# A change to a kernel

A Trainium2 kernel in raw Bass. Each change is traced through the code before it is run; then its result is given, and at the end why.

## The inputs

From the reference program:

~~~python
D_MODEL = 1024
BATCH = 1
SEQ = 512
DEPTH = 2
GRID_W = 64
CTX_LEN = 256
EPS = 1e-6
LRU_WIDTH = D_MODEL // 2
LRU_BLOCKS = 8
LRU_BLOCK_W = LRU_WIDTH // LRU_BLOCKS
LRU_C = 8.0
CONV_W = 4
CONV_LEFT = 2
ATT_HEADS = 4
ATT_DH = 64
ATT_DV = 2 * ATT_DH
ATT_QK_W = ATT_HEADS * 2 * ATT_DH
ATT_WIDTH = ATT_HEADS * ATT_DV
Q_BLOCK = 128
ROPE_BASE = 10000.0
EVEN_IN = 2 * LRU_WIDTH + 2 * ATT_QK_W + ATT_WIDTH
EVEN_MIX = LRU_WIDTH + ATT_WIDTH
S5_GROUP = 16
S5_GROUPS = D_MODEL // S5_GROUP
S5_STATE = 64
S5_CHUNK = 128
N_EXPERTS = 64
TOP_K = 6
D_EXPERT = 256
ROUTED_SCALE = 2.5
MOE_BLOCK = 128
kernel_name = 'hybrid_rglru_diffattn_s5_moe_prefix_dit'
~~~

The reference program's inputs, by name, type and shape:

~~~text
x: float32 [1, 512, 1024]
c: float32 [1, 1024]
ctx: float32 [1, 256, 1024]
c_ctx: float32 [1024]
mod_w: float32 [2, 1024, 6144]
mod_b: float32 [2, 6144]
norm1_g: float32 [2, 1024]
norm2_g: float32 [2, 1024]
ar_w_in: float32 [1, 1024, 2560]
ar_w_out: float32 [1, 1024, 1024]
lru_conv_w: float32 [1, 4, 512]
lru_conv_b: float32 [1, 512]
lru_lam: float32 [1, 2, 512]
lru_r_w: float32 [1, 2, 8, 64, 64]
lru_r_b: float32 [1, 2, 512]
lru_i_w: float32 [1, 2, 8, 64, 64]
lru_i_b: float32 [1, 2, 512]
attn_q_g: float32 [1, 64]
attn_k_g: float32 [1, 64]
attn_lam_q1: float32 [1, 64]
attn_lam_k1: float32 [1, 64]
attn_lam_q2: float32 [1, 64]
attn_lam_k2: float32 [1, 64]
attn_subln_g: float32 [1, 128]
s5_a_re: float32 [1, 2, 64, 64]
s5_a_im: float32 [1, 2, 64, 64]
s5_log_step: float32 [1, 2, 64, 64]
s5_b_re: float32 [1, 2, 64, 64, 16]
s5_b_im: float32 [1, 2, 64, 64, 16]
s5_c_re: float32 [1, 2, 64, 16, 64]
s5_c_im: float32 [1, 2, 64, 16, 64]
s5_d: float32 [1, 1024]
s5_glu_w: float32 [1, 1024, 2048]
s5_glu_b: float32 [1, 2048]
router_w: float32 [2, 1024, 64]
router_bias: float32 [2, 64]
exp_w_gate: float32 [2, 64, 1024, 256]
exp_w_up: float32 [2, 64, 1024, 256]
exp_w_down: float32 [2, 64, 256, 1024]
sh_w_gate: float32 [2, 1024, 256]
sh_w_up: float32 [2, 1024, 256]
sh_w_down: float32 [2, 256, 1024]
~~~

## The kernel

This version passes the check below. Parts that the changes do not touch are left out, as marked.

~~~python
import math
from contextlib import ExitStack
import numpy as np
import concourse.bass as bass
from concourse import mybir
F32, BF16, I32, U32 = mybir.dt.float32, mybir.dt.bfloat16, mybir.dt.int32, mybir.dt.uint32
ALU = mybir.AluOpType
ACT = mybir.ActivationFunctionType
AX = mybir.AxisListType
P = 128
D = 1024
KD = D // P
# ... lines 13 to 27 left out
    def wait(self):
        self.eng.wait_ge(self.sem, self.n)
# ... lines 30 to 45 left out
def mixer0(nc, io, st):
    x, QK, ident, modc = st['x'], st['rows'], st['ident'], st['modc']
    ctx = ExitStack()
    with nc.cleanup_on_exit(), ctx:
# ... lines 50 to 65 left out
        R, I, A, T = (RIAT[:, j] for j in range(4))
# ... lines 67 to 99 left out
        S = {n: sem(n) for n in names.split()}
# ... lines 101 to 103 left out
        UNITS = [(t, h) for t in range(NT0) for h in range(NH)]
# ... lines 105 to 116 left out
        def _(sp):
# ... lines 118 to 147 left out
        def _(pool):
# ... lines 149 to 153 left out
        def _(act):
# ... lines 155 to 224 left out
            def exps(u):
                t, _ = UNITS[u]
# ... lines 227 to 237 left out
            for u, (t, _) in enumerate(UNITS):
# ... lines 239 to 252 left out
        def _(dve):
# ... lines 254 to 435 left out
        def _(pe):
# ... lines 437 to 600 left out
def moe_blocks(nc, io, st, layer, n_tok, ctx_tiles):
# ... lines 602 to 615 left out
    with nc.cleanup_on_exit(), ctx:
# ... lines 617 to 631 left out
        idf = [sb(f"idf{s}", [P, 1]) for s in "wn"]
# ... lines 633 to 657 left out
        zero, hot, thresh, above, nblk, cumb, le, own, prior, cnt, rw, rbias, iota_e, top, item, first, tabf = carve(
            slots[0][1], (D, NT * NE * TOP_K, 2 * NE * NT, 2 * NE * NT, 2 * NE, 2 * NE, 2 * NE, NE, NE, NE, KD * NE, NE, NE,
                          8 * NT, 1, 2, 8))
# ... lines 661 to 672 left out
        ss = sb("ss", [P, NT])
# ... lines 674 to 704 left out
        S = [{n: sem(f"{n}_{s}") for n in
# ... lines 706 to 733 left out
        def _(sp):
# ... lines 735 to 821 left out
        def _(pool):
# ... lines 823 to 908 left out
                pool.wait_ge(gathered[0][b], (nw + (6 - b)) // 3 * 16)
                pool.wait_ge(gathered[1][b], (nn + (6 - b)) // 3 * 16)
            pool.sem_inc(R['added'], 1)
        @block.scalar
        def _(act):
            def evac_wide(b, half):
                act.activation(xT_w[b % 2][:, 4 * half:4 * half + 4, :], pT_w.rearrange("p (k c) -> p k c", c=P),
                               ACT.Copy).then_inc(W['xT_done'], 1)
            def evac_narrow(b):
                act.activation(xT_n[b % 2], pT_n.rearrange("p (k c) -> p k c", c=P), ACT.Copy).then_inc(N['xT_done'], 1)
            for t in range(NT):
                if t:
                    act.wait_ge(R['sq_done'], t)
                act.activation(junk, x[:, t, :], ACT.Square, accum_out=ss[:, t:t + 1]).then_inc(R['sq_done'], 1)
            act.wait_ge(R['var_done'], 1)
            act.activation(ss[:], ss[:], ACT.Sqrt).then_inc(R['sqrt_done'], 1)
            for t in range(NT):
                for half in range(2):
                    act.wait_ge(R['trans_done'], 2 * t + half + 1)
                    act.activation(hT[:, 4 * half:4 * half + 4, t * P:(t + 1) * P],
                                   pT[:, half].rearrange("p (k c) -> p k c", c=P), ACT.Copy).then_inc(R['hT_done'], 1)
            act.wait_ge(R['logit_done'], NT)
            act.activation(aff, pL[:, 0:NT * NE].rearrange("p (t e) -> p t e", e=NE), ACT.Sigmoid).then_inc(R['aff_done'], 1)
            for t in range(NT):
                act.wait_ge(R['sh_gu'], t + 1)
                if t >= 2:
                    act.wait_ge(R['sh_hid_done'], t - 1)
                act.activation(sh_sil[:, t % 2], pGU[t % 2][:, 0, :], ACT.Silu).then_inc(R['sh_silu'], 1)
            def shared_turned(t):
                act.wait_ge(R['sh_hidT_mm'], t + 1)
                if t >= 2:
                    act.wait_ge(R['sh_y_mm'], 2 * (t - 1))
                act.activation(sh_hidT[:, t % 2], pHTs[t % 2], ACT.Copy).then_inc(R['sh_hidT_done'], 1)
            def store_start(t):
                act.wait_ge(R['init'], t + 1)
                act.dma_start(accs[0][t * P:(t + 1) * P, :], x[:, t, :]).then_inc(init_out[t], 16)
            rows = {'w0': [0, 0], 'w1': [0, 1], 'n': [0, None]}
            shared_turned(0)
            for t in range(NT):
                if t + 1 < NT:
                    shared_turned(t + 1)
                if t >= 2:
                    act.wait_ge(R['init'], t - 1)
                for n in range(2):
                    act.wait_ge(R['sh_y_mm'], 2 * t + n + 1)
                    act.activation(ysh[t % 2][:, n * 512:(n + 1) * 512], pY[:, n * 512:(n + 1) * 512], ACT.Copy).then_inc(R['sh_y_done'], 1)
                if t:
                    store_start(t - 1)
                for what in LEAD[NT - PICKED + t]:
                    if what == 'pick':
                        continue
                    b, half = rows[what]
                    if half is None:
                        act.wait_ge(N['xT_mm'], b + 1)
                        evac_narrow(b)
                    else:
                        act.wait_ge(W['xT_mm'], 2 * b + half + 1)
                        evac_wide(b, half)
                    rows[what][0] += 1
            def silu_wide(i, q, b):
                act.wait_ge(W['gu_mm'], i + 1 + WIDE_RING)
                act.wait_ge(W['hid_done'], i + 1)
                act.activation(hsil_w, pGU_w[:, 0, :], ACT.Silu).then_inc(W['silu_done'], 1)
            def silu_narrow(i, q, b):
                act.wait_ge(N['gu_mm'], i + 1 + NARROW_RING)
                act.wait_ge(N['hid_done'], i + 1)
                act.activation(hsil_n, pGU_n[:, b % 2, 0, :], ACT.Silu).then_inc(N['silu_done'], 1)
            def rest_wide(i, q, b):
                for half in range(2):
                    act.wait_ge(W['xT_mm'], i * 2 + 5 + half)
                    evac_wide(b, half)
            def rest_narrow(i, q, b):
                act.wait_ge(N['xT_mm'], i + 3)
                evac_narrow(b)
            store_start(NT - 1)
            act.wait_ge(R['tab_in'], 16)
            trips(act, count(act, 0), count(act, 1),
                  ((0, silu_wide, 0), (1, silu_narrow, 0), (0, rest_wide, 0), (1, rest_narrow, 0)))
        @block.vector
        def _(dve):
# ... lines 989 to 994 stand in the diff
                                              op0=ALU.add, op1=ALU.mult))
            gains(0)
            dve.wait_ge(R['sq_done'], NT)
            done(dve.tensor_scalar(ss[:], ss[:], 1.0 / D, EPS, ALU.mult, ALU.add))
            done.wait()
            dve.reciprocal(ss[:], ss[:]).then_inc(R['var_done'], 1)
            dve.wait_ge(R['sqrt_done'], 1)
            for t in range(NT):
                s = 1 if t >= NT - ctx_tiles else 0
                if ctx_tiles and t == NT - ctx_tiles:
                    gains(1)
                    done.wait()
                if t:
                    dve.wait_ge(R['h_done'], t)
                done(dve.scalar_tensor_tensor(out=junk, in0=x[:, t, :], scalar=ss[:, t:t + 1],
                                              in1=scale[:, s, :], op0=ALU.mult, op1=ALU.mult))
                done.wait()
                dve.tensor_tensor(x_rows(h[:, t, :]), by_feature(junk), by_feature(shift[:, s, :]),
                                  ALU.add).then_inc(R['h_done'], 1)
            def shared_hidden(t):
                dve.wait_ge(R['sh_silu'], t + 1)
                dve.tensor_tensor(sh_hid[:, t], sh_sil[:, t % 2], pGU[t % 2][:, 1, :], ALU.mult).then_inc(R['sh_hid_done'], 1)
            dve.wait_ge(R['consts'], 12)
            dve.wait_ge(R['rest_in'], 64)
            dve.wait_ge(R['aff_done'], 1)
            done(dve.tensor_tensor(sel, aff, rbias.rearrange("p (o e) -> p o e", o=1).to_broadcast([P, NT, NE]), ALU.add))
            done.wait()
            for t in range(NT):
                done(dve.max(top[:, t, :], sel[:, t, :]))
            done.wait()
            for t in range(NT):
                done(dve.max_index(topi[:, t, :], top[:, t, :], sel[:, t, :]))
            done.wait()
            done(dve.tensor_copy(topf, topi))
            done.wait()
            for t in range(NT):
                done(dve.tensor_tensor(
                    hot[:, t], iota_e.rearrange("p (e o) -> p e o", o=1).to_broadcast([P, NE, TOP_K]),
                    topf[:, t:t + 1, 0:TOP_K].to_broadcast([P, NE, TOP_K]), ALU.is_equal))
            done.wait()
            done(dve.tensor_reduce(mask, hot, AX.X, ALU.add))
            done.wait()
            dve.tensor_copy(maskb, mask).then_inc(R['mask_done'], 1)
            shared_hidden(0)
            done(dve.tensor_tensor(gate, aff, mask, ALU.mult))
            done.wait()
            done(dve.tensor_reduce(gsum, gate, AX.X, ALU.add))
            done.wait()
            done(dve.reciprocal(gsum, gsum))
            done.wait()
            done(dve.scalar_tensor_tensor(out=gate, in0=gate, scalar=ROUTED_SCALE,
                                          in1=gsum.rearrange("p (t o) -> p t o", o=1).to_broadcast([P, NT, NE]),
                                          op0=ALU.mult, op1=ALU.mult))
            shared_hidden(1)
            dve.wait_ge(R['rank_mm'], 1)
            done(dve.tensor_copy(cnt, pL[:, NT * NE:NT * NE + NE]))
            done(dve.scalar_tensor_tensor(out=rank[:], in0=pL[:, 0:NT * NE].rearrange("p (t e) -> p t e", e=NE),
                                          scalar=1.0, in1=mask, op0=ALU.add, op1=ALU.mult))
            done.wait()
            done(dve.tensor_tensor(above, cnt.rearrange("p (a e t) -> p a e t", a=1, t=1).to_broadcast([P, 2, NE, NT]),
                                   thresh, ALU.is_gt))
            done(dve.tensor_scalar_add(rank[:], rank[:], -1.0))
            done.wait()
            done(dve.tensor_reduce(nblk, above, AX.X, ALU.add))
            done.wait()
            done(dve.tensor_tensor(nblk[:, 1], nblk[:, 1], nblk[:, 0], ALU.subtract))
            done.wait()
            for kind in range(2):
                done(dve.tensor_tensor_scan(cumb[:, kind], nblk[:, kind], nblk[:, kind], 0.0, ALU.add, ALU.bypass))
            done.wait()
            done(dve.tensor_scalar(le, cumb, item[:, 0:1], None, ALU.is_le))
            for kind in range(2):
                done(dve.tensor_copy(tabf[:, 4 * kind + 2:4 * kind + 3], cumb[:, kind, NE - 1:NE]))
                done(dve.tensor_tensor(tabf[:, 4 * kind + 3:4 * kind + 4], cumb[:, 0, NE - 1:NE], cumb[:, 1, NE - 1:NE], ALU.max))
            done.wait()
            done(dve.tensor_reduce(first, le, AX.X, ALU.add))
            done(dve.tensor_tensor(prior, le[:, 0], nblk[:, 0], ALU.mult))
            done.wait()
            done(dve.tensor_scalar(first, first, float(NE - 1), None, ALU.min))
            done(dve.tensor_reduce(tabf[:, 1:2], prior, AX.X, ALU.add))
# ... lines 1075 to 1108 left out
            def tokens(kind, i, b):
                dve.wait_ge(S[kind]['idx_mm'], i + 1)
                dve.tensor_reduce(gslot[kind][b][:], pI[:, kind, 2:5], AX.X, ALU.add).then_inc(S[kind]['gate_sum'], 1)
                dve.tensor_reduce(idf[kind][:], pI[:, kind, 0:2], AX.X, ALU.add).then_inc(S[kind]['id_sum'], 1)
                dve.wait_ge(S[kind]['gate_sum'], i + 1)
                dve.wait_ge(S[kind]['id_sum'], i + 1)
                if streams > 1:
                    dve.tensor_scalar(late_row[kind][b][:], idf[kind][:], float(LAT - BIG), None, ALU.is_ge)\
                       .then_inc(S[kind]['row_in'], 1)
                if kind:
                    dve.tensor_scalar(idx[1][b][:], idf[1][:], 2.0, row_base[:, 0:1], ALU.mult, ALU.add)\
                       .then_inc(N['idx_done'], 1)
                else:
                    dve.tensor_scalar_add(idx[0][b][:], idf[0][:], float(BIG)).then_inc(W['idx_done'], 1)
# ... lines 1123 to 1210 left out
        def _(pe):
# ... lines 1212 to 1385 left out
SG, SI, SP_, SL = 64, 16, 64, 8
# ... lines 1387 to 1409 left out
def prepare(nc, io, st):
    x, rows, ident, modc, cT = (st[name] for name in ('x', 'rows', 'ident', 'modc', 'cT'))
    ctx = ExitStack()
    with nc.cleanup_on_exit(), ctx:
# ... lines 1414 to 1425 left out
        ss = sb("ss", [P, NT0])
# ... lines 1427 to 1452 left out
        S = {n: sem(n) for n in names.split()}
# ... lines 1454 to 1472 left out
        def _(sp):
# ... lines 1474 to 1499 left out
        def _(pool):
# ... lines 1501 to 1515 left out
        def _(act):
# ... lines 1517 to 1535 left out
            for kind, n in ORDER:
                if kind == 'tile':
# ... lines 1538 to 1550 left out
                    if n == THREE - 1:
                        for t in range(NT0):
                            act.wait_ge(S['x_in'], 16 * NT0)
                            act.activation(rows[:, t, :], x[:, t, :], ACT.Square, accum_out=ss[:, t:t + 1]).then_inc(S['sq_done'], 1)
                    continue
                if n == NB - 1:
                    act.wait_ge(S['var_done'], 1)
                    act.activation(ss[:], ss[:], ACT.Sqrt).then_inc(S['sd_done'], 1)
# ... lines 1559 to 1591 left out
        def _(dve):
# ... lines 1593 to 1683 left out
            for b in range(NB):
                h = b % 2
                if b == 6:
                    dve.wait_ge(S['sq_done'], NT0)
                    done(dve.tensor_scalar(ss[:], ss[:], 1.0 / D, EPS, ALU.mult, ALU.add))
                    done.wait()
                    dve.reciprocal(ss[:], ss[:]).then_inc(S['var_done'], 1)
# ... lines 1691 to 1722 left out
            for t in range(NT0):
                dve.tensor_scalar(rows[:, t, :], x[:, t, :], ss[:, t:t + 1], None, ALU.mult).then_inc(S['rows_done'], 1)
        @block.tensor
        def _(pe):
# ... lines 1727 to 1790 left out
def s5_mixer(nc, io, st):
    NCL, NCC = 64, 32
    NCK = NCL + NCC
# ... lines 1794 to 1796 left out
    with nc.cleanup_on_exit(), ctx:
# ... lines 1798 to 1826 left out
        ss = sb("ss", [NCK, SL])
# ... lines 1828 to 1839 left out
        S = {n: sem(n) for n in names.split()}
# ... lines 1841 to 1853 left out
        def _(sp):
# ... lines 1855 to 1903 left out
        def _(pool):
# ... lines 1905 to 1922 left out
        def _(act):
            for s in range(SL):
# ... lines 1925 to 1927 left out
                act.activation(UV[0:NCK, 0:D], X[:, s, :], ACT.Square,
                               accum_out=ss[:, s:s + 1]).then_inc(S['sq_done'], 1)
            act.wait_ge(S['var_done'], 1)
            act.activation(ss[:], ss[:], ACT.Sqrt).then_inc(S['sd_done'], 1)
# ... lines 1932 to 1975 left out
        def _(dve):
            done = Counter(dve, S['chain'])
            for _ in range(20):
# ... lines 1979 to 2002 left out
            done(dve.tensor_scalar(ss[:], ss[:], 1.0 / D, EPS, ALU.mult, ALU.add))
            done.wait()
            dve.reciprocal(ss[:], ss[:]).then_inc(S['var_done'], 1)
            dve.wait_ge(S['sd_done'], 1)
            dve.wait_ge(S['x_sum'], SL)
            for s in range(SL):
                dve.tensor_scalar(Xn[:, :, s, :], X[:, s, :].rearrange("p (g j) -> p g j", j=SI), ss[:, s:s + 1], None,
# ... lines 2010 to 2097 left out
        def _(pe):
# ... lines 2099 to 2231 left out
~~~

## The check

Each version is built for the chip and then run in the instruction-level simulator with its race detector on. The run must end, and the outputs must be finite and agree with the reference within bounds. A version can fail by a data race, a semaphore race, a deadlock, NaN or inf, wrong values, a read of memory that it has not written, or a refusal by the build. The simulator fills memory that was never written with NaN and refuses most reads of bytes that still belong to an earlier tile. The race detector takes semaphore waits and drains, with what follows from them, as order. Queue order serves between TensorE's matmuls and transposes, except in the row-tile case below; on another engine it does not order a compute instruction's write after an earlier compute instruction's read, whatever the distance. It also counts as data races, when nothing orders them, two engines on one PSUM bank and 32-partition quadrant, reads included; two matmuls from different row tiles of one tiling mode into one bank and quadrant; and two Pool instructions in which different Q7 cores both read or both write the same 16 partitions, the cores being counted from each operand's start partition. A wait on an engine's compute instruction covers its earlier compute instructions. Most reads of SBUF or PSUM bytes last written under another tensor's name are refused, padding included.

## Change 1, to the kernel above

~~~diff
--- before.py
+++ after.py
@@ -989,6 +989,9 @@
             done = Counter(dve, R['chain'])
             dve.memset(row_base[0:64], 2.0 * BIG).then_inc(R['consts'], 1)
             dve.memset(row_base[64:P], 2.0 * BIG + 1.0).then_inc(R['consts'], 1)
+            for _ in range(32):
+                done(dve.memset(ss[:, 0:1], 0.0))
+                done.wait()
             def gains(s):
                 dve.wait_ge(mod_in[s], 32 if s else 48)
                 done(dve.scalar_tensor_tensor(out=scale[:, s, :], in0=scale[:, s, :], scalar=1.0, in1=gain,
~~~

### Trace

1. The diff has one hunk, in `_(dve)` of `moe_blocks`. After the two `row_base` memsets and before `gains(0)`, it adds 32 trips of `done(dve.memset(ss[:, 0:1], 0.0))` followed by `done.wait()`. It touches SBUF tensor `ss` (`[P, NT]`, fp32 if `sb` defaults so), column 0, and the semaphore `R['chain']` through `done`. No PSUM bank, shape or allocation changes.

2. Legality. `ss[:, 0:1]` is a `[128, 1]` SBUF slice and the write is a VectorE memset of a constant. VectorE may write SBUF, and column 0 starts at the tensor's own start. The name `ss` is bound earlier by `ss = sb("ss", [P, NT])`. No space is added. This closes on the operand side.

3. The chain count. `done = Counter(dve, R['chain'])` is made just above. `wait` is `self.eng.wait_ge(self.sem, self.n)`. If each `done(...)` raises the semaphore and `n` by one, trip 0 waits for 1, trip 15 for 16, and trip 31 for 32. Later calls in `gains(0)` continue from 33 upward, since `n` moves with the semaphore. The body of `Counter.__call__` is left out, but every printed use in this `_(dve)` goes through the same object. Each wait needs only the memset directly before it on the same queue, so no cycle arises. The 32 memsets write the same bytes, and each is separated from the next by a completed wait, so they do not race with one another.

4. The `consts` increments. The two `row_base` memsets keep their `.then_inc(R['consts'], 1)`, and the new instructions do not touch `consts`. `dve.wait_ge(R['consts'], 12)` sees the same increments as before.

5. Who else writes `ss[:, 0]`? In `_(act)` of the same block, the first queued instruction comes from
`for t in range(NT): if t: act.wait_ge(R['sq_done'], t)` and
`act.activation(junk, x[:, t, :], ACT.Square, accum_out=ss[:, t:t + 1]).then_inc(R['sq_done'], 1)`.
At t = 0 the guard `if t` is false, so there is no wait. The instruction writes `ss[:, 0:1]` on all 128 partitions. At t = 1 the wait is `sq_done >= 1` and column 1 is written. A middle trip writes its own column t, and the last writes column NT-1. Only trip 0 meets the added writes.

6. Does anything order ScalarE's trip 0 after the 32 memsets? That needs a wait on the scalar queue for a semaphore that VectorE, or an engine that has waited for VectorE, raises after them. The first such wait in print is `act.wait_ge(R['var_done'], 1)`, which stands after the whole Square loop. The lines between `def _(act)` and that loop are printed in full and are only the helper definitions `evac_wide` and `evac_narrow`, which are not called there. No wait on `chain` or `consts` precedes trip 0. This direction is open.

7. Does anything order the memsets after trip 0? VectorE's first wait on the squares is `dve.wait_ge(R['sq_done'], NT)`, which follows `gains(0)` and hence the added loop. Inside the loop the only waits are on `R['chain']`, raised by VectorE's own memsets. The lines above the loop are the `Counter` and two memsets, with no wait. This direction is open too. The Trainium skill's overview says the engines run their own instruction streams in parallel and meet only through semaphores, so shared entry into the block puts neither write first.

8. Could the block's start help? At most it could order both engines after earlier work, but not against each other. The suspicion of step 5 therefore stands: two unordered writes to column 0 of `ss`, a write-after-write pair across engines.

9. Value effect. A memset landing after the Square's accumulator write leaves `ss[:, 0] = 0`. Then `dve.tensor_scalar(ss[:], ss[:], 1.0 / D, EPS, ...)` gives 1e-6, its reciprocal 1e6 and the Sqrt 1e3, so tile 0 of `h` would be scaled by 1000: finite but wrong. With 32 serial memsets each exposing its own fixed latency against one 1024-element Square, this ordering is plausible. It depends on timing, whereas the missing order does not.

10. Remaining neighbours. `gains(0)` begins with `dve.wait_ge(mod_in[s], 32 if s else 48)` and works on `scale` and `gain`, apart from `ss`. The later reads of `ss` by VectorE follow `sq_done >= NT`, and the chain waits have covered the memsets. ScalarE's Sqrt follows `var_done`. These close.

11. Weighing. The unordered pair of writes to `ss[:, 0:1]`, by VectorE's memsets and ScalarE's Square at t = 0, exists on every schedule and lies at the start of the block. Wrong values are a secondary consequence that depends on timing. No deadlock or build refusal was found. The forecast is a data race on `ss`, reported at the first call of `moe_blocks`.

Verdict before the run: it fails with a data race (chance of passing: 3 in 100).

### Result

The version failed with a data race.

~~~text
RaceCondition: Single-core race (core 0)
WRITE(ss_l0) without proper synchronization with prior op WRITE(ss_l0) which is Activation instruction #387, but this WRITE is only synchronized with Activation instructions through #386.
Prior Instruction I-5322 : ACT Activation out=[dt.float32@slotn0_l0_set+5120:[[6144, 128], [1, 1024]], dt.float32@ss_l0_set:[[6, 128], [1, 1]]] in=[dt.float32@x_set:[[6144, 128], [1, 1024]], 0, 1, 0] func=ActivationFunctionType.Square  update:S[sq_done_l0]++1
Current Instruction I-5764 : DVE Memset out=[dt.float32@ss_l0_set:[[6, 128], [1, 1]]] mode=Const constant=0  update:S[chain_l0]++1
~~~

## Trying a fix

Steps 5 to 7 found it: Activation #387 (I-5322) writes `ss_l0` column 0, and DVE memset I-5764 is synchronized only through #386. ScalarE must wait for all 32 `chain_l0` increments before its first Square, so that the sum of squares lands last.

~~~diff
--- before.py
+++ after.py
@@ -917,4 +917,5 @@
             def evac_narrow(b):
                 act.activation(xT_n[b % 2], pT_n.rearrange("p (k c) -> p k c", c=P), ACT.Copy).then_inc(N['xT_done'], 1)
+            act.wait_ge(R['chain'], 32)
             for t in range(NT):
                 if t:
~~~

The count reaches 32 only when the last memset has completed, so every memset precedes the Square at t = 0. VectorE itself waits for 32 before raising `chain` further, so later increments are ordered after the counted ones. The memsets wait on nothing from ScalarE, so no cycle arises. The remaining risk is the left-out `Counter` body, which likely starts at zero and steps by one, or another user of `chain`. Chance of passing: 93 in 100.

The patched version passed the check.

The run confirms that the race is gone and that no second fault appears in the check; the patched version was not run on a chip. The patch cures the fault and keeps all 32 memsets. It gives up the overlap of ScalarE's Square loop with them. The count of 32 rests on the left-out body of `Counter`, as the forecast says. A VectorE wait for the first Square instead would order the pair but let the memsets erase its sum.

## Why change 1 failed

The deciding rule is in the check: two engines' accesses to the same bytes, at least one of them a write, need an order by waits or drains. Before the change, `dve.wait_ge(R['sq_done'], NT)` stood before VectorE's first touch of `ss` and protected it.

A chip could be harmed: the Trainium skill's architecture overview calls unsynced concurrent access to the same memory a real hazard. A memset landing after the Square would erase tile 0's sum (not run).

The trace in hindsight. The forecast was right. Steps 5 to 7 decided it, and they hold. The message's `_l0` names agree with step 11's first call. Step 3's absolute values 1, 16, 32 and 33 rest on the left-out body of `Counter`; the pass of the patched version, whose added wait is for 32, agrees with them. Step 8 rests on unseen block entry, and the message fits it. Step 9's chain 0, 1e-6, 1e6, 1e3 recounts correctly, but which write lands last was not shown by the runs.

To carry over. When a VectorE write to a buffer is added ahead of VectorE's existing wait for ScalarE's writes to it, check that waits or drains order the new write against every ScalarE access to the same bytes; VectorE's waits on a semaphore that only VectorE raises give no such order.
